# A change to a kernel

A Trainium2 kernel in raw Bass for eight cores. Each change is traced through the code before it is run; then its result is given, and at the end why.

## The inputs

From the reference program:

~~~python
D_MODEL = 1024
BATCH = 8
SEQ = 2048
DEPTH = 4
N_META = 16
EXPAND = 2
D_INNER = EXPAND * D_MODEL
POOL_WINDOWS = (2, 4, 8, 16)
N_POOL_GROUPS = len(POOL_WINDOWS)
POOL_GROUP = D_INNER // N_POOL_GROUPS
GLA_HEADS = 4
GLA_DK_TOTAL = D_INNER // 2
GLA_DK = GLA_DK_TOTAL // GLA_HEADS
GLA_DV = D_INNER // GLA_HEADS
GATE_RANK = 16
GATE_TAU = 16.0
CHUNK = 64
EPS = 1e-6
N_POOL_LAYERS = (DEPTH + 1) // 2
N_GLA_LAYERS = DEPTH // 2
GLA_IN = 2 * GLA_DK_TOTAL + 2 * D_INNER + GATE_RANK
kernel_name = "hybrid_pool_gla_meta_trunk"
def setup_inputs(seed: int = 0) -> dict:
    key = jax.random.key(seed)
    ks = jax.random.split(key, 16)
    f32 = jnp.float32
    nrm = lambda k, shape, s: jax.random.normal(k, shape, f32) * s
    return {
        "x": nrm(ks[0], (BATCH, SEQ, D_MODEL), 1.0),
        "meta": nrm(ks[1], (N_META, D_MODEL), 1.0),
        "final_norm": 1.0 + nrm(ks[2], (D_MODEL,), 0.02),
        "pool_norm": 1.0 + nrm(ks[3], (N_POOL_LAYERS, D_MODEL), 0.02),
        "pool_w_in": nrm(ks[4], (N_POOL_LAYERS, D_MODEL, 2 * D_INNER), D_MODEL ** -0.5),
        "pool_w_grp": nrm(ks[5], (N_POOL_LAYERS, N_POOL_GROUPS, POOL_GROUP, POOL_GROUP), POOL_GROUP ** -0.5),
        "pool_scale": 1.0 + nrm(ks[6], (N_POOL_LAYERS, D_INNER), 0.02),
        "pool_w_out": nrm(ks[7], (N_POOL_LAYERS, D_INNER, D_MODEL), D_INNER ** -0.5),
        "gla_norm": 1.0 + nrm(ks[8], (N_GLA_LAYERS, D_MODEL), 0.02),
        "gla_w_in": nrm(ks[9], (N_GLA_LAYERS, D_MODEL, GLA_IN), D_MODEL ** -0.5),
        "gla_w_gate2": nrm(ks[10], (N_GLA_LAYERS, GATE_RANK, GLA_DK_TOTAL), GATE_RANK ** -0.5),
        "gla_b_gate": nrm(ks[11], (N_GLA_LAYERS, GLA_DK_TOTAL), 0.1),
        "gla_head_norm": 1.0 + nrm(ks[12], (N_GLA_LAYERS, D_INNER), 0.02),
        "gla_w_out": nrm(ks[13], (N_GLA_LAYERS, D_INNER, D_MODEL), D_INNER ** -0.5),
    }
~~~

## The kernel

This version passes the check below. Parts that the changes do not touch are left out, as marked.

~~~python
from contextlib import ExitStack
import heapq
import numpy as np
import concourse.bass as bass
import concourse.mybir as mybir
from concourse.bass_utils import run_bass_kernel_spmd
F32 = mybir.dt.float32
BF16 = mybir.dt.bfloat16
AF = mybir.ActivationFunctionType
ALU = mybir.AluOpType
D = 1024
SEQ = 2048
NMETA = 16
L = SEQ + NMETA
NT = 17
DI = 2048
WINS = (2, 4, 8, 16)
EPS = 1e-6
ENGS = ("pe", "act", "dve", "pool", "sp")
class Buf:
    __slots__ = ("name", "lw", "rd", "psum", "lo", "hi", "phase", "over")
    def __init__(self, name, psum=False, lo=None, hi=None, phase=None):
        self.name = name
        self.lw = None
        self.rd = []
        self.psum = psum
        self.lo, self.hi, self.phase = lo, hi, phase
        self.over = []
class Op:
    __slots__ = ("i", "eng", "fn", "deps", "dur", "tail", "sem", "bytes", "idx", "semval", "done", "prio", "users", "nd", "vc", "start", "lat", "port", "boost")
class Prog:
    SEM = 120.0
    PE_SLACK = 200.0
    DMA_NS_PER_BYTE = 1.0 / 270.0
    DMA_FIX = 2200.0
    def __init__(self):
        self.ops = []
        self.dsems = {}
        self.boost = 0.0
    def _touch(self, op, reads, writes):
        deps = {}
        def need(o, raw):
            if o is None or o is op:
                return
            deps[o.i] = deps.get(o.i, False) or raw
# ... lines 46 to 69 left out
    def _new(self, eng, fn, reads, writes, dur, tail):
        op = Op()
        op.i = len(self.ops)
        op.eng, op.fn, op.dur, op.tail = eng, fn, dur, tail
        op.sem, op.bytes, op.lat, op.port, op.boost = None, 0, 0.0, False, self.boost
        op.prio = (op.i, op.i)
        self.ops.append(op)
        self._touch(op, reads, writes)
        return op
    def op(self, eng, fn, reads, writes, dur, tail=150.0, port=False):
        o = self._new(eng, fn, reads, writes, dur, tail)
        o.port = port
        return o
    def dma(self, queue, sem, fn, reads, writes, nbytes, lat=0.0):
        op = self._new(queue, fn, reads, writes, 570.0 if queue == "pool" else 60.0, 0.0)
        op.lat = lat
        op.sem, op.bytes = sem, nbytes
        self.dsems.setdefault(sem, 0)
        return op
# ... lines 89 to 103 left out
        def release(o):
            t = 0.0
            for d in o.deps:
                do = ops[d]
                lat = self.SEM + (self.PE_SLACK if o.eng == "pe" else 0.0)
                if do.eng == o.eng and do.sem is None:
                    lat = 0.0
                t = max(t, do.done + lat)
            heapq.heappush(future[o.eng], (t, o.prio, o.i))
# ... lines 113 to 232 left out
    def emit(self, nc, E):
        esem = {e: E(nc.semaphore("s_" + e)) for e in ENGS}
        dsem = {s: E(nc.semaphore("d_" + s)) for s in self.dsems}
        block = E(nc.Block())
        def replay(e, h):
            for waits, o in self.q[e]:
                for k, v in waits.items():
                    h.wait_ge(esem[k] if k in esem else dsem[k], v)
                ins = o.fn(h)
                if ins is None:
                    continue
                if o.sem is not None:
                    ins.then_inc(dsem[o.sem], 16)
                else:
                    ins.then_inc(esem[e], 1)
        @block.tensor
        def _(h):
            replay("pe", h)
        @block.scalar
        def _(h):
            replay("act", h)
        @block.vector
        def _(h):
            replay("dve", h)
        @block.gpsimd
        def _(h):
            replay("pool", h)
        @block.sync
        def _(h):
            replay("sp", h)
def host_consts():
    c = np.zeros((128, 512), np.float32)
    c[:, 320:336] = np.tile(np.concatenate([np.triu(np.ones((16, 16), np.float32)), np.zeros((16, 16), np.float32)]), (4, 1))
    c[:, 0:128] = c[:, 128:256] = np.triu(np.ones((128, 128), np.float32))
    inv = np.ones((4, 16), np.float32)
    for g, w in enumerate(WINS):
        for t in range(16):
            inv[g, t] = float(w) / min(t + 1, w)
    c[:, 256:320] = inv.reshape(1, 64)
    return c
BLOCKS = [([0, 1], 0, 144)] + [([2 * k, 2 * k + 1], 144 + 256 * (k - 1), 256) for k in range(1, 8)] + [([16], 1936, 128)]
NB = len(BLOCKS)
BOOST = 8000.0
LAZY = 4
LZ = (1,)
FT = NB - 2
FB = NB - 2
GROUPS = (1, 3, 2, 0)
LAG = {2: 2, 4: 2, 8: 4, 16: 4}
def tile_col0(i):
    return 0 if i == 0 else NMETA + (i - 1) * 128
def free_n(ap):
    n = 1
    for s in ap.shape[1:]:
        n *= s
    return n
def build(n_layers=4):
    nc = bass.Bass("TRN2", target_bir_lowering=False, dynamic_dma_scratch_size=4096)
    dt = lambda name, shape: nc.dram_tensor(name, shape, F32, kind="ExternalInput").ap()
# ... lines 292 to 298 left out
    out = nc.dram_tensor("out", [128, 8 * SEQ], F32, kind="ExternalOutput").ap()
    P = Prog()
    es = ExitStack()
    E = es.enter_context
    sb = lambda name, shape, dtype: E(nc.sbuf_tensor(name, shape, dtype))
    hS = sb("h", [128, 8 * L], F32)
    hB = [hS[:, 8 * c0:8 * (c0 + n)].rearrange("p (k n) -> p k n", k=8) for _, c0, n in BLOCKS]
    hnT = sb("hnT", [128, 8, L], BF16)
    Wt = [[sb("W%d%d" % (s, p), [128, 4096], BF16) for p in range(4)] for s in range(2)]
# ... lines 308 to 315 left out
    gT = sb("gT", [128, 40], F32)
    epsc = sb("epsc", [128, 1], F32)
    Wglr = sb("Wglr", [128, 8, 32], BF16)
    wg2 = sb("wg2", [128, 512], BF16)
# ... lines 320 to 323 left out
    PS = [E(nc.psum_tensor("ps%d" % i, [128, 512], F32)) for i in range(8)]
    bank = [Buf("bank%d" % i, psum=True) for i in range(8)]
    hb = [Buf("h%d" % i) for i in range(NB)]
    hnTb = [Buf("hnT%d" % i) for i in range(NT)]
    Wb = [[[Buf("W%d%d%d" % (s, p, q)) for q in range(4)] for p in range(4)] for s in range(2)]
    b_vec, b_gT = Buf("vec"), Buf("gT")
    b_glrT = [Buf("glrT%d" % i) for i in range(NB)]
    b_wglr, b_wg2 = Buf("wglr"), [Buf("wg2a"), Buf("wg2b")]
    b_sqA = Buf("sqA")
    b_sqh_, b_sql_ = [Buf("sqh0"), Buf("sqh1")], [Buf("sql0"), Buf("sql1")]
    plan = [
        ("Eq", 0, F32, [128, 2, 256]), ("Ek", 2048, F32, [128, 2, 256]),
        ("qe0", 4096, BF16, [128, 2, 256]), ("qe1", 5120, BF16, [128, 2, 256]),
        ("ke0", 6144, BF16, [128, 2, 256]), ("ke1", 7168, BF16, [128, 2, 256]),
        ("kd0", 8192, BF16, [128, 2, 2, 128]), ("kd1", 9216, BF16, [128, 2, 2, 128]),
        ("vb0", 10240, BF16, [128, 512]), ("vb1", 11264, BF16, [128, 512]), ("vb2", 12288, BF16, [128, 512]),
        ("el0", 13312, F32, [128, 2, 2]), ("el1", 13344, F32, [128, 2, 2]),
        ("el2", 13376, F32, [128, 2, 2]), ("el3", 13408, F32, [128, 2, 2]),
        ("U0", 13440, F32, [128, 4, 272]), ("S0", 13440, F32, [128, 512]), ("S1", 15488, F32, [128, 512]),
        ("SB", 17792, F32, [128, 4, 272]), ("la", 17792, F32, [128, 2, 256]), ("Sb00", 19840, BF16, [128, 512]), ("Sb01", 20864, BF16, [128, 512]),
        ("sg0", 22144, F32, [128, 2, 256]), ("gs0", 22144, F32, [128, 2, 256]),
        ("sg1", 24192, F32, [128, 2, 256]), ("gs1", 24192, F32, [128, 2, 256]),
        ("Y0", 26240, BF16, [128, 4, 256]), ("sz0", 26240, BF16, [128, 4, 256]),
        ("Y1", 28288, BF16, [128, 4, 256]), ("sz1", 28288, BF16, [128, 4, 256]),
        ("Y2", 30336, BF16, [128, 4, 256]), ("sz2", 30336, BF16, [128, 4, 256]),
        ("U1", 32384, F32, [128, 4, 272]), ("onesf", 0, F32, [128, 128]), ("sqT", 22144, F32, [128, 8, 128]), ("yt", 32384, F32, [128, 4, 256]),
        ("SA", 36736, F32, [128, 4, 272]), ("o2", 36736, BF16, [128, 4, 128]), ("o2s", 37760, F32, [128, 2, 128]),
        ("rs", 38784, F32, [128, 256]), ("os", 39808, BF16, [128, 256]), ("am0", 40320, BF16, [128, 256]),
        ("am1", 41088, BF16, [128, 256]), ("Sb10", 41600, BF16, [128, 512]), ("Sb11", 42624, BF16, [128, 512]),
    ]
    ARENA = 43648
    arena = sb("arena", [128, ARENA // 4], F32)
    base = nc.sbuf_base - ARENA
    A, T = {}, {}
    for name, lo, dtype, shape in plan:
        size = (2 if dtype == BF16 else 4) * int(np.prod(shape[1:]))
        T[name] = nc.alloc_sbuf_tensor_at(name, shape, dtype, offset=base + lo)
        b = Buf(name, lo=lo, hi=lo + size)
        for c in A.values():
            if b.lo < c.hi and c.lo < b.hi:
                b.over.append(c)
                c.over.append(b)
        A[name] = b
    def mm(reads, writes, lst, side=1):
        dur = 0.0
        for o_, l_, r_, st, sp_ in lst:
            dur += max(28.0, (free_n(r_) / 2.4 + 2.5) / side)
        def fn(e):
            ins = None
            for o_, l_, r_, st, sp_ in lst:
                ins = e.matmul(o_, lhsT=l_, rhs=r_, start=st, stop=sp_)
            return ins
        P.op("pe", fn, reads, writes, dur, 170.0)
    def act(reads, writes, out_, in_, func, scale=1.0, bias=0.0, psum=False):
        dur = free_n(in_) / 1.2 + (165.0 if psum else 200.0)
        for v in (scale, bias):
            if not isinstance(v, float):
                dur += 93.0
        kw = {}
        if not (isinstance(bias, float) and bias == 0.0):
            kw["bias"] = bias
        return P.op("act", lambda e: e.activation(out=out_, in_=in_, func=func, scale=scale, **kw), reads, writes, dur, 60.0)
    def dve_dur(n):
        return n / 0.96 + 150.0
    def stt(reads, writes, out_, a, s, b, op0, op1):
        P.op("dve", lambda e: e.scalar_tensor_tensor(out=out_, in0=a, scalar=s, in1=b, op0=op0, op1=op1),
             reads, writes, dve_dur(free_n(out_)) + (0.0 if isinstance(s, float) else 55.0), 40.0, not any(b_.psum for b_ in reads))
    def tt(eng, reads, writes, out_, a, b, op):
        n = free_n(out_)
        P.op(eng, lambda e: e.tensor_tensor(out=out_, in0=a, in1=b, op=op), reads, writes,
             dve_dur(n) if eng == "dve" else n * 1.95 + 180.0, 60.0, not any(b_.psum for b_ in reads))
    def copy(eng, reads, writes, out_, a):
        n = free_n(out_)
        P.op(eng, lambda e: e.tensor_copy(out=out_, in_=a), reads, writes,
             dve_dur(n) if eng == "dve" else n * 1.0 + 190.0, 60.0, eng == "pool")
    def dma(queue, sem, out_, in_, reads, writes, nbytes):
        P.dma(queue, sem, lambda q: q.dma_start(out=out_, in_=in_), reads, writes, nbytes)
    b_tri, b_iw, b_seg, b_kem, b_mtri = Buf("tri"), Buf("iw"), Buf("seg"), Buf("kem"), Buf("mtri")
    b_ones, b_eps, b_nb = Buf("ones"), Buf("eps"), Buf("nb")
    P.op("dve", lambda e: e.memset(ones[:], 1.0), [], [b_ones], 100.0)
    P.op("dve", lambda e: e.memset(epsc[:], EPS), [], [b_eps], 100.0)
    P.op("pool", lambda e: e.memset(kem[:], 0.0), [], [b_kem], 300.0)
    P.op("pool", lambda e: e.memset(seg[:], 1.0), [], [b_seg], 600.0)
    P.op("pool", lambda e: e.memset(seg[:, :].rearrange("p (s m) -> p s m", s=4)[:, :, 0:1], 0.0), [], [b_seg], 200.0)
    def warm(k):
        mm([b_ones], [bank[0]], [(PS[0][:, 0:128], ones[:], ones[:], True, True) for _ in range(k)])
    pscale = lambda j, c: vec[:, 16 * j + c:16 * j + c + 1]
    hnorm = lambda j, c: vec[:, 32 + 16 * j + c:32 + 16 * j + c + 1]
    def load_x(bi):
        tiles, c0, n = BLOCKS[bi]
        dma("pool", "x%d" % bi, hS[:, 8 * c0:8 * (c0 + n)], x[:, 8 * c0:8 * (c0 + n)], [], [hb[bi]], 128 * 8 * n * 4)
    units = [(li, u) for li in range(n_layers) for u in range(4)]
    def wload(ui, p, c0, c1, dst, name, bufs, after=None):
        op = P.dma("pool", name, lambda q: q.dma_start(out=dst, in_=wpack[ui][:, c0:c1]), [], bufs, 128 * (c1 - c0) * 4)
        if after is not None:
            op.deps[after.i] = True
        return op
    wg_at = {}
    pend = []
    def last_pe():
        return next(o for o in reversed(P.ops) if o.eng == "pe")
    def quarter(ui, p, c, q, dq=None):
        s = ui % 2
        d = q if dq is None else dq
        def go():
            wload(ui, p, c, c + 1024, Wt[s][p][:, 1024 * d:1024 * d + 1024], "W%d%d%d" % (s, p, d), [Wb[s][p][d]], last_pe())
        pend.append((ui, go))
    def pump(k):
        for _ in range(min(k, len(pend))):
            pend.pop(0)[1]()
    def load_unit(ui):
        if ui >= len(units):
            return
        li, u = units[ui]
        s = ui % 2
        W = Wt[s]
        if li % 2 == 0:
            if ui == 0:
                wg_at[ui] = (Wt[1][2][:, 2048:4096], Wb[1][2][2:4])
                load_x(0)
                load_x(1)
                wload(ui, 2, 0, 2048, wg_at[ui][0], "Wg", Wb[1][2][2:4])
                def piece(p, q):
                    wload(ui, p, 4096 * p + 2048 * q, 4096 * p + 2048 * q + 2048, W[p][:, 2048 * q:2048 * q + 2048],
                          "Wi%d%d" % (p, q), Wb[s][p][2 * q:2 * q + 2])
                piece(3, 0)
                piece(3, 1)
                load_x(2)
                piece(1, 0)
                piece(1, 1)
                load_x(3)
                wload(ui, 2, 8192, 12288, W[2][:], "Wi2", Wb[s][2])
                for i in range(4, NB):
                    load_x(i)
            else:
                wg_at[ui] = (W[2][:, 0:2048], Wb[s][2][0:2])
                for q in range(4):
                    quarter(ui, 3, 12288 + 1024 * q, q)
                for q in range(2):
                    quarter(ui, 2, 1024 * q, q)
                for q in range(4):
                    quarter(ui, 1, 4096 + 1024 * q, q)
        else:
            for p in range(4):
                for q in range(4):
                    quarter(ui, p, 4096 * p + 1024 * q, q)
    later = []
    def defer(k, fn):
        later.append([k, fn])
    def slot():
        due = []
        for it in later:
            it[0] -= 1
            if it[0] <= 0:
                due.append(it)
        for it in due:
            later.remove(it)
        for it in due:
            it[1]()
    rot = [0]
    projs = [(0, 1, 2, 3)]
    def proj_bank():
        b = projs[0][rot[0] % len(projs[0])]
        rot[0] += 1
        return b
    orot = [0]
    outs = [(4, 5, 6)]
    def out_bank():
        b = outs[0][orot[0] % len(outs[0])]
        orot[0] += 1
        return b
    statb = [7]
    def fold(ui, part):
        s = ui % 2
        W = Wt[s]
# ... lines 499 to 513 left out
    def fold_later(ui):
        if ui < len(units) and units[ui][0] % 2 == 0:
            for part in range(4):
                defer(part + 1, lambda part=part: fold(ui, part))
    def norm1(bi, eng="pool", after=None, direct=False):
        tiles, c0, n = BLOCKS[bi]
        hts = [hnTb[t_] for t_ in tiles]
# ... lines 521 to 540 left out
    def norm2(li, bi):
        tiles, c0, n = BLOCKS[bi]
        hts = [hnTb[t_] for t_ in tiles]
        k_ = bi % 2
# ... lines 545 to 565 left out
        else:
            a0 = max(c0, NMETA)
            o0 = a0 - c0
            for kc in range(8):
                stt([hb[bi], b_rb, b_gT], [halves[bi][kc // 4] if bi >= FT else hb[bi]], hB[bi][:, kc, o0:n], hB[bi][:, kc, o0:n], gT[:, 32 + kc:33 + kc], r[:, o0:n],
                    ALU.mult, ALU.mult)
                if bi >= FT and kc % 4 == 3:
                    dma("sp", "out%d%d" % (bi, kc // 4), out[:, 8 * (a0 - NMETA):8 * (c0 + n - NMETA)].rearrange("p (k n) -> p k n", k=8)[:, kc - 3:kc + 1, :],
                        hB[bi][:, kc - 3:kc + 1, o0:n], [halves[bi][kc // 4]], [], 128 * 4 * n * 4)
            ov = out[:, 8 * (a0 - NMETA):8 * (c0 + n - NMETA)].rearrange("p (k n) -> p k n", k=8)
            if bi < FT:
                dma("sp", "out%d" % (bi % 4), ov, hB[bi][:, :, o0:n], [hb[bi]], [], 128 * 8 * n * 4)
    def glr_block(bi):
        tiles, c0, n = BLOCKS[bi]
        b = proj_bank() if statb[0] is None else statb[0]
        mm([hnTb[t_] for t_ in tiles] + [b_wglr], [bank[b]],
           [(PS[b][32 * q:32 * q + 32, 0:n], Wglr[:, 2 * q + e_, :], hnT[:, 2 * q + e_, c0:c0 + n], e_ == 0, e_ == 1)
            for e_ in range(2) for q in range(4)], 2)
        act([bank[b]], [b_glrT[bi]], glrT[:, c0:c0 + n], PS[b][:, 0:n], AF.Copy, psum=True)
    def lazy(li, step, second):
        bi = LAZY + step - second
        if li - 1 not in LZ or not LAZY <= bi < NB:
            return
        if second:
            norm2(li, bi)
        else:
            norm1(bi)
    def after_block(li, bi):
        if li in LZ and bi >= LAZY:
            return
        norm1(bi, "pool", None, li == n_layers - 1 and bi >= FB)
        def rest():
            norm2(li + 1 if li + 1 < n_layers else 4, bi)
            if li + 1 < n_layers and (li + 1) % 2 == 1:
                defer(2, lambda: glr_block(bi))
        defer(3, rest)
    def gla_consts(j):
        dma("pool", "wglr", Wglr[:, :, :], wglrp[j].rearrange("p (kc n) -> p kc n", kc=8), [hb[NB - 1]], [b_wglr], 128 * 8 * 32 * 4)
        for hd in range(2):
            load_wg2(j, hd)
    def load_wg2(j, hd):
        k = hd % 2
        dma("pool", "wg2%d" % k, wg2[:, k * 256:(k + 1) * 256], wg2p[j][:, hd * 256:(hd + 1) * 256], [b_wglr], [b_wg2[k]], 128 * 1024)
    def resid(bi, Wo, wb, y, yb, lo):
        tiles, c0, n = BLOCKS[bi]
        w = n - lo
        for g in range(4):
            b = out_bank()
            po = PS[b][:, 0:2 * w].rearrange("p (f m) -> p f m", f=2)
            mm([yb] + wb, [bank[b]],
               [(po[:, f, :], Wo[:, kc, (2 * g + f) * 128:(2 * g + f + 1) * 128], y[:, kc, lo:n], kc == 0, kc == 3)
                for f in range(2) for kc in range(4)])
            hh = hB[bi][:, 2 * g:2 * g + 2, lo:n]
            tt("dve", [bank[b], hb[bi]], [hb[bi]], hh, hh, po, ALU.add)
    def pool_layer(li, ui0):
        j = li // 2
        projs[0] = (0, 1, 2, 3)
        outs[0] = (4, 5, 6)
        statb[0] = 7
        for gi in range(4):
            ui = ui0 + gi
            u = GROUPS[gi]
            w = WINS[u]
            s = ui % 2
            W = Wt[s]
            Wc = W[0][:, :].rearrange("p (kc n) -> p kc n", kc=8)
            Wz = W[1][:, :].rearrange("p (k kc n) -> p k kc n", k=2, kc=8)
            Wo = W[2][:, :].rearrange("p (oc n) -> p oc n", oc=4)
            def pool_block(bi, gi=gi, ui=ui, s=s, Wo=Wo, w=w, u=u, Wc=Wc, Wz=Wz):
                tiles, c0, n = BLOCKS[bi]
                rd = [hnTb[t_] for t_ in tiles]
                Un = "U%d" % ((gi * NB + bi) % 2)
                Uo = "U%d" % ((gi * NB + bi + 1) % 2)
                Yn = "Y%d" % ((gi * NB + bi) % 3)
                U, Up, Y = T[Un], T[Uo], T[Yn]
                def zproj(ks=(0, 1)):
                    for k in ks:
                        b = proj_bank()
                        pz = PS[b][:, 0:2 * n].rearrange("p (f m) -> p f m", f=2)
                        mm(rd + Wb[s][1][2 * k:2 * k + 2], [bank[b]],
                           [(pz[:, f, :], Wz[:, k, kc, f * 128:(f + 1) * 128], hnT[:, kc, c0:c0 + n], kc == 0, kc == 7)
                            for f in range(2) for kc in range(8)])
                        sg = T["sg%d" % k]
                        sgb = A["sg%d" % k]
                        act([bank[b]], [sgb], sg[:, :, 0:n], pz, AF.Exp, scale=-1.0, psum=True)
                        act([sgb], [sgb], sg[:, :, 0:n], sg[:, :, 0:n], AF.Ln, bias=1.0)
                        act([sgb], [sgb], sg[:, :, 0:n], sg[:, :, 0:n], AF.Exp, scale=-1.0)
                        tt("dve", [bank[b], sgb], [A[Yn]], Y[:, 2 * k:2 * k + 2, 0:n], pz, sg[:, :, 0:n], ALU.mult)
                def uproj(ks=(0, 1)):
                    if 0 not in ks:
                        pass
                    elif bi == 0:
                        P.op("pool", lambda e, U=U: e.memset(U[:, :, 0:16], 0.0), [], [A[Un]], 200.0)
                    else:
                        pn = BLOCKS[bi - 1][2]
                        copy("pool", [A[Uo]], [A[Un]], U[:, :, 0:16], Up[:, :, pn:pn + 16])
                    for k in ks:
                        b = proj_bank()
                        pu = PS[b][:, 0:2 * n].rearrange("p (f m) -> p f m", f=2)
                        mm(rd + Wb[s][0], [bank[b]],
                           [(pu[:, f, :], Wc[:, kc, (2 * k + f) * 128:(2 * k + f + 1) * 128], hnT[:, kc, c0:c0 + n], kc == 0, kc == 7)
                            for f in range(2) for kc in range(8)])
                        for f in range(2):
                            act([bank[b], b_vec], [A[Un]], U[:, 2 * k + f, 16:16 + n], pu[:, f, :], AF.Copy,
                                scale=pscale(j, u * 4 + 2 * k + f), psum=True)
                def chain():
                    def finish():
                        resid(bi, Wo, Wb[s][2], Y, A[Yn], 0)
                        if gi == 3:
                            after_block(li, bi)
                        if bi == NB - 1:
                            load_unit(ui + 2)
                    e_ = 16 + n
                    steps = {2: [], 4: [("SA", "U", 14, 1), ("SB", "SA", 16, 2)],
                             8: [("SA", "U", 10, 1), ("SB", "SA", 12, 2), ("SA", "SB", 16, 4)],
                             16: [("SA", "U", 2, 1), ("SB", "SA", 4, 2), ("SA", "SB", 8, 4), ("SB", "SA", 16, 8)]}[w]
                    fin = None
                    for dst, src, a, d in steps:
                        sn = Un if src == "U" else src
                        tt("pool", [A[sn]], [A[dst]], T[dst][:, :, a:e_], T[sn][:, :, a:e_], T[sn][:, :, a - d:e_ - d], ALU.add)
                        fin = dst
                    if w == 2:
                        fin = "SA" if bi % 2 else "SB"
                        tt("pool", [A[Un]], [A[fin]], T[fin][:, :, 16:e_], U[:, :, 15:e_ - 1], U[:, :, 16:e_], ALU.subtract)
                        if bi == 0:
                            P.op("pool", lambda e, fin=fin: e.memset(T[fin][:, :, 16:17], 0.0), [], [A[fin]], 200.0)
                        F = T[fin]
                        stt([A[fin], A[Yn]], [A[Yn]], Y[:, :, 0:n], F[:, :, 16:e_], 0.5, Y[:, :, 0:n], ALU.mult, ALU.mult)
                        defer(LAG[w], finish)
                        return
                    F = T[fin]
                    if bi == 0:
                        iw = invw[:, u * 16:u * 16 + 16].unsqueeze(1).to_broadcast([128, 4, 16])
                        tt("dve", [A[fin], b_iw], [A[fin]], F[:, :, 16:32], F[:, :, 16:32], iw, ALU.mult)
                    stt([A[fin], A[Un]], [A[fin]], F[:, :, 16:e_], F[:, :, 16:e_], 1.0 / w, U[:, :, 16:e_], ALU.mult, ALU.subtract)
                    tt("dve", [A[fin], A[Yn]], [A[Yn]], Y[:, :, 0:n], F[:, :, 16:e_], Y[:, :, 0:n], ALU.mult)
                    defer(LAG[w], finish)
                return zproj, uproj, chain
            if li == 0 and gi == 0:
                norm1(0, "dve")
                norm2(0, 0)
                warm(130)
                norm1(1, "dve")
                norm2(0, 1)
                for part in range(4):
# ... lines 711 to 713 left out
            for bi, (zproj, uproj, chain) in enumerate(parts):
# ... lines 715 to 748 left out
                    fold_later(ui + 1)
                if gi == 1 and bi == 0 and li + 1 < n_layers:
                    gla_consts((li + 1) // 2)
    kds = [[[Buf("kd%d%d%d" % (p_, dc, i_)) for i_ in range(2)] for dc in range(2)] for p_ in range(2)]
    def gla_layer(li, ui0):
        j = li // 2
        last = li == n_layers - 1
        steps = [(hd, bi) for hd in range(4) for bi in range(NB)]
        NS = len(steps)
        la, Eq, Ek = T["la"], T["Eq"], T["Ek"]
        prev_el = [None]
        b_kds = kds
        def offs_of(bi):
            tiles, c0, n = BLOCKS[bi]
            return [(t_, tile_col0(t_) - c0, NMETA if t_ == 0 else 128) for t_ in tiles]
        def weights(hd):
            s = (ui0 + hd) % 2
            W = Wt[s]
            return s, [W[0][:, 0:2048].rearrange("p (kc n) -> p kc n", kc=8), W[0][:, 2048:4096].rearrange("p (kc n) -> p kc n", kc=8),
                       W[1][:, :].rearrange("p (kc n) -> p kc n", kc=8), W[2][:, :].rearrange("p (kc n) -> p kc n", kc=8),
                       W[3][:, :].rearrange("p (oc n) -> p oc n", oc=4)]
        def gates(k_):
            if k_ >= NS:
                return
            hd, bi = steps[k_]
            tiles, c0, n = BLOCKS[bi]
            el, b_el = T["el%d" % (k_ % 4)], A["el%d" % (k_ % 4)]
            gb = proj_bank()
            pg = PS[gb][:, 0:2 * n].rearrange("p (f m) -> p f m", f=2)
            mm([b_glrT[bi], b_wg2[hd % 2]], [bank[gb]],
               [(pg[:, dc, :], wg2[:, (hd % 2) * 256 + dc * 128:(hd % 2) * 256 + (dc + 1) * 128], glrT[:, c0:c0 + n], True, True)
                for dc in range(2)])
            for dc in range(2):
                act([bank[gb], b_nb], [A["la"]], la[:, dc, 0:n], pg[:, dc, :], AF.Exp, scale=-1.0,
                    bias=nbias[:, j * 8 + hd * 2 + dc:j * 8 + hd * 2 + dc + 1], psum=True)
            act([A["la"]], [A["la"]], la[:, :, 0:n], la[:, :, 0:n], AF.Ln, bias=1.0)
            if n == 256:
                P.op("dve", lambda e: e.tensor_tensor_scan(
                    out=Eq[:, :, :].rearrange("p a b -> p (a b)"), data0=seg[:, :], data1=la[:, :, :].rearrange("p a b -> p (a b)"),
                    initial=0.0, op0=ALU.mult, op1=ALU.add), [A["la"], b_seg], [A["Eq"]], 512 * 2 / 0.96 + 154.0, 40.0, True)
            else:
                for dc in range(2):
                    for t_, o, m in offs_of(bi):
                        P.op("dve", lambda e, dc=dc, o=o, m=m: e.tensor_tensor_scan(
                            out=Eq[:, dc, o:o + m], data0=ones[:, 0:m], data1=la[:, dc, o:o + m], initial=0.0, op0=ALU.mult, op1=ALU.add),
                            [A["la"], b_ones], [A["Eq"]], m * 2 / 0.96 + 154.0, 40.0, True)
            act([A["Eq"]], [A["Ek"]], Ek[:, :, 0:n], Eq[:, :, 0:n], AF.Exp, scale=1.0 / 16)
            act([A["Eq"]], [A["Eq"]], Eq[:, :, 0:n], Eq[:, :, 0:n], AF.Exp, scale=-1.0 / 16)
            for k, (t_, o, m) in enumerate(offs_of(bi)):
                copy("pool", [A["Eq"]], [b_el], el[:, :, k:k + 1], Eq[:, :, o + m - 1:o + m])
            if bi == NB - 1 and hd < 2:
                load_wg2(j, hd + 2)
        def qk(k_, which):
            if k_ >= NS:
                return
            hd, bi = steps[k_]
            s, (Wq, Wk, Wv, Wz, Wo) = weights(hd)
            tiles, c0, n = BLOCKS[bi]
            par = k_ % 2
            rd = [hnTb[t_] for t_ in tiles]
            qe, ke, kd = T["qe%d" % par], T["ke%d" % par], T["kd%d" % par]
            b_qe, b_ke = A["qe%d" % par], A["ke%d" % par]
            for dst, bd, Wm in (((ke, b_ke, Wk),), ((qe, b_qe, Wq),))[which]:
                b = proj_bank()
                pq = PS[b][:, 0:2 * n].rearrange("p (f m) -> p f m", f=2)
                mm(rd + Wb[s][0], [bank[b]],
                   [(pq[:, dc, :], Wm[:, kc, dc * 128:(dc + 1) * 128], hnT[:, kc, c0:c0 + n], kc == 0, kc == 7)
                    for dc in range(2) for kc in range(8)])
                if dst is qe:
                    stt([bank[b], A["Eq"]], [bd], qe[:, :, 0:n], pq, 0.0625, Eq[:, :, 0:n], ALU.mult, ALU.mult)
                else:
                    tt("dve", [bank[b], A["Ek"]], [bd], ke[:, :, 0:n], pq, Ek[:, :, 0:n], ALU.mult)
                    for dc in range(2):
                        if n == 256:
                            P.dma("sp", "kd%d%d" % (par, dc), lambda q, dc=dc: q.dma_start_transpose(out=kd[:, dc, :, :], in_=ke[:, dc, :]),
                                  [b_ke], b_kds[par][dc], 65536, 1000.0)
                        elif n == 144:
                            if dc == 0:
                                copy("pool", [b_ke], [b_kem], kem[:, :, :, 0:16], ke[:, :, 0:16].unsqueeze(2).to_broadcast([128, 2, 4, 16]))
                            for i_, src in enumerate((kem[:, dc, :, :].rearrange("p a b -> p (a b)"), ke[:, dc, 16:144])):
                                P.dma("sp", "kd%d%d%d" % (par, dc, i_), lambda q, dc=dc, i_=i_, src=src: q.dma_start_transpose(
                                    out=kd[:, dc, i_:i_ + 1, :], in_=src),
                                    [b_kem if i_ == 0 else b_ke], [b_kds[par][dc][i_]], 32768, 1000.0)
        def v(k_):
            hd, bi = steps[k_]
            s, (Wq, Wk, Wv, Wz, Wo) = weights(hd)
            tiles, c0, n = BLOCKS[bi]
            rd = [hnTb[t_] for t_ in tiles]
            for t_, o, m in offs_of(bi):
                b = proj_bank()
                vn = "vb%d" % (t_ % 3)
                if t_ == 0:
                    mm(rd + Wb[s][1], [bank[b]],
                       [(PS[b][32 * q:32 * q + 32, :], hnT[:, 2 * q + e_, 0:32], Wv[:, 2 * q + e_, :], e_ == 0, e_ == 1)
                        for e_ in range(2) for q in range(4)], 4)
                else:
                    mm(rd + Wb[s][1], [bank[b]],
                       [(PS[b][:, :], hnT[:, kc, c0 + o:c0 + o + 128], Wv[:, kc, :], kc == 0, kc == 7) for kc in range(8)])
                act([bank[b]], [A[vn]], T[vn][:, :], PS[b][:, :], AF.Copy, psum=True)
        def z(k_):
            hd, bi = steps[k_]
            s, (Wq, Wk, Wv, Wz, Wo) = weights(hd)
            tiles, c0, n = BLOCKS[bi]
            rd = [hnTb[t_] for t_ in tiles]
            sz, b_sz = T["sz%d" % (k_ % 3)], A["sz%d" % (k_ % 3)]
            for k in range(2):
                b = proj_bank()
                pz = PS[b][:, 0:2 * n].rearrange("p (f m) -> p f m", f=2)
                mm(rd + Wb[s][2], [bank[b]],
                   [(pz[:, f, :], Wz[:, kc, (2 * k + f) * 128:(2 * k + f + 1) * 128], hnT[:, kc, c0:c0 + n], kc == 0, kc == 7)
                    for f in range(2) for kc in range(8)])
                gs, gsb = T["gs%d" % k], A["gs%d" % k]
                act([bank[b]], [gsb], gs[:, :, 0:n], pz, AF.Exp, scale=-1.0, psum=True)
                act([gsb], [gsb], gs[:, :, 0:n], gs[:, :, 0:n], AF.Ln, bias=1.0)
                act([gsb], [gsb], gs[:, :, 0:n], gs[:, :, 0:n], AF.Exp, scale=-1.0)
                for f in range(2):
                    stt([bank[b], gsb, b_vec], [b_sz], sz[:, 2 * k + f, 0:n], pz[:, f, :], hnorm(j, hd * 4 + 2 * k + f), gs[:, f, 0:n],
                        ALU.mult, ALU.mult)
        def att(k_):
            hd, bi = steps[k_]
            tiles, c0, n = BLOCKS[bi]
            par = k_ % 2
            qe, ke, am, b_am = T["qe%d" % par], T["ke%d" % par], T["am%d" % par], A["am%d" % par]
            todo = [x for x in offs_of(bi) if not (last and x[0] == 0)]
            lhs = lambda t_, o, dc: kem[:, dc, :, :].rearrange("p a b -> p (a b)") if t_ == 0 else ke[:, dc, o:o + 128]
            mm([A["ke%d" % par], A["qe%d" % par]] + ([b_kem] if bi == 0 else []), [bank[3]],
               [(PS[3][:, o:o + m], lhs(t_, o, dc), qe[:, dc, o:o + m], dc == 0, dc == 1) for t_, o, m in todo for dc in range(2)])
            if n == 256:
                tt("dve", [bank[3], b_tri], [b_am], am[:, 0:n], PS[3][:, 0:n], tri[:, 0:n], ALU.mult)
            else:
                for t_, o, m in todo:
                    mk, b_mk = (mtri, b_mtri) if t_ == 0 else (tri, b_tri)
                    tt("dve", [bank[3], b_mk], [b_am], am[:, o:o + m], PS[3][:, o:o + m], mk[:, 0:m], ALU.mult)
        def core(k_, k):
            hd, bi = steps[k_]
            t_, o, m = offs_of(bi)[k]
            par = k_ % 2
            qe, am = T["qe%d" % par], T["am%d" % par]
            b_qe, b_am = A["qe%d" % par], A["am%d" % par]
            sz, b_sz = T["sz%d" % (k_ % 3)], A["sz%d" % (k_ % 3)]
            vn = "vb%d" % (t_ % 3)
            vb = T[vn]
            yt, o2, o2s, os = T["yt"], T["o2"], T["o2s"], T["os"]
            if not (last and t_ == 0):
                po = PS[5][:, 0:4 * m].rearrange("p (f m) -> p f m", f=4)
                lst = []
                sn = ["Sb%d%d" % ((t_ + 1) % 2, dc) for dc in range(2)]
                for ec in range(4):
                    lst.append((po[:, ec, :], vb[:, ec * 128:(ec + 1) * 128], am[:, o:o + m], True, t_ == 0))
                    if t_ > 0:
                        for dc in range(2):
                            lst.append((po[:, ec, :], T[sn[dc]][:, ec * 128:(ec + 1) * 128], qe[:, dc, o:o + m], False, dc == 1))
                mm([A[vn], b_am, b_qe] + ([A[x] for x in sn] if t_ > 0 else []), [bank[5]], lst)
                act([bank[5]], [A["o2"]], o2[:, :, 0:m], po, AF.Square, psum=True)
                tt("dve", [bank[5], b_sz], [A["yt"]], yt[:, :, o:o + m], po, sz[:, :, o:o + m], ALU.mult)
                if not (last and hd == 3 and bi >= FT):
                    tt("pool", [A["o2"]], [A["o2s"]], o2s[:, :, 0:m], o2[:, 0:2, 0:m], o2[:, 2:4, 0:m], ALU.add)
                    tt("pool", [A["o2s"]], [A["os"]], os[:, o:o + m], o2s[:, 0, 0:m], o2s[:, 1, 0:m], ALU.add)
        def rowsum(k_, k):
            hd, bi = steps[k_]
            t_, o, m = offs_of(bi)[k]
            mm([A["o2"], b_ones], [bank[3]], [(PS[3][:, o:o + m], ones[:], T["o2"][:, ec, 0:m], ec == 0, ec == 3) for ec in range(4)])
        def kv(k_, k):
            hd, bi = steps[k_]
            t_, o, m = offs_of(bi)[k]
            if t_ == NT - 1:
                return
            par = k_ % 2
            kd = T["kd%d" % par]
            el, b_el = T["el%d" % (k_ % 4)], A["el%d" % (k_ % 4)]
            vn = "vb%d" % (t_ % 3)
            vb = T[vn]
            for dc in range(2):
                b = out_bank()
                S, b_S = T["S%d" % dc], A["S%d" % dc]
                sn = "Sb%d%d" % (t_ % 2, dc)
                mm([b_kds[par][dc][k], A[vn]], [bank[b]], [(PS[b][:, :], kd[:, dc, k, :], vb[:, :], True, True)])
                if t_ == 0:
                    copy("dve", [bank[b]], [b_S], S[:, :], PS[b][:, :])
                else:
                    pe_, pk_, pb_ = prev_el[0]
                    stt([bank[b], b_S, pb_], [b_S], S[:, :], S[:, :], pe_[:, dc, pk_:pk_ + 1], PS[b][:, :], ALU.mult, ALU.add)
                act([b_S, b_el], [A[sn]], T[sn][:, :], S[:, :], AF.Copy, scale=el[:, dc, k:k + 1])
            prev_el[0] = (el, k, b_el)
        def scale(k_):
            hd, bi = steps[k_]
            tiles, c0, n = BLOCKS[bi]
            lo = NMETA if last and bi == 0 else 0
            sz, b_sz = T["sz%d" % (k_ % 3)], A["sz%d" % (k_ % 3)]
            yt, os, rs = T["yt"], T["os"], T["rs"]
            direct = last and hd == 3 and bi >= FT
            if direct:
                rowsum(k_, len(tiles) - 1)
            else:
                mm([A["os"], b_ones], [bank[3]], [(PS[3][:, lo:n], ones[:], os[:, lo:n], True, True)])
            act([bank[3], b_eps], [A["rs"]], rs[:, lo:n], PS[3][:, lo:n], AF.Ln, scale=1.0 / 512, bias=epsc[:, 0:1], psum=True)
            act([A["rs"]], [A["rs"]], rs[:, lo:n], rs[:, lo:n], AF.Exp, scale=-0.5)
            tt("dve" if direct and bi == NB - 1 else "pool", [A["yt"], A["rs"]], [b_sz], sz[:, :, lo:n], yt[:, :, lo:n],
               rs[:, lo:n].unsqueeze(1).to_broadcast([128, 4, n - lo]), ALU.mult)
        gates(0)
        qk(0, 0)
        slot()
        qk(0, 1)
        gates(1)
        slot()
        projs[0] = (0, 1, 2, 4)
        outs[0] = (6, 7)
        statb[0] = None if last else 3
        for k_, (hd, bi) in enumerate(steps):
            ui = ui0 + hd
            nt = len(BLOCKS[bi][0])
            z(k_)
            slot()
            if hd == 0:
                lazy(li, bi, 1)
                lazy(li, bi, 0)
            att(k_)
            v(k_)
            kv(k_, 0)
            slot()
            core(k_, 0)
            qk(k_ + 1, 0)
            if nt > 1:
                kv(k_, 1)
                if last and hd == 3 and bi >= FT:
                    rowsum(k_, 0)
            qk(k_ + 1, 1)
            slot()
            if nt > 1:
                core(k_, 1)
            gates(k_ + 2)
            defer(1, lambda k_=k_: scale(k_))
            def finish(k_=k_, hd=hd, bi=bi, ui=ui):
                s, (Wq, Wk, Wv, Wz, Wo) = weights(hd)
                resid(bi, Wo, Wb[s][3], T["sz%d" % (k_ % 3)], A["sz%d" % (k_ % 3)], NMETA if last and bi == 0 else 0)
                if hd == 3:
                    after_block(li, bi)
                if bi == NB - 1:
                    load_unit(ui + 2)
            defer(2, finish)
            if last and k_ == NS - 1:
                P.op("dve", lambda e: e.memset(T["onesf"][:], 1.0), [], [A["onesf"]], 150.0)
            pump(2)
            if bi == 4:
                assert len([x for x in pend if x[0] == ui + 1]) <= 8
                fold_later(ui + 1)
            if bi == NB - 1:
                assert not pend
    P.op("act", lambda e: e.activation(out=epsc[:], in_=epsc[:], func=AF.Copy), [b_eps], [b_eps], 100.0)
    dma("sp", "gT", gT[:], gainT[:, :], [], [b_gT], 20480)
    dma("sp", "vec", vec[:], vecp[:, :], [], [b_vec], 40960)
    dma("sp", "cst3", invw[:], cst[:, 256:320], [], [b_iw], 32768)
    warm(140)
    load_unit(0)
    dma("pool", "cst2", tri[:], cst[:, 0:256], [hb[NB - 1]], [b_tri], 131072)
    dma("pool", "cst4", mtri[:], cst[:, 320:336], [hb[NB - 1]], [b_mtri], 8192)
    P.op("dve", lambda e: e.tensor_scalar(out=nbias[:], in0=vec[:, 64:80], scalar1=-1.0, scalar2=None, op0=ALU.mult),
         [b_vec, hb[3]], [b_nb], 100.0)
    load_unit(1)
    for li in range(n_layers):
# ... lines 1009 to 1020 left out
    tail.sem, tail.fn = None, (lambda e: None)
    P.q["sp"].append((fin, tail))
    P.emit(nc, E)
    es.close()
    build.prog = P
    return nc
_NC_CACHE = {}
def prep_inputs(x, meta, final_norm, pool_norm, pool_w_in, pool_w_grp, pool_scale, pool_w_out,
# ... lines 1029 to 1034 left out
    for li in range(4):
        j = li // 2
        for gi in range(4):
            W = wp[4 * li + gi]
# ... lines 1039 to 1076 left out
def tokens_of(o):
    parts = []
    for _, c0, n in BLOCKS:
        a, b = max(c0, NMETA) - NMETA, c0 + n - NMETA
        parts.append(o[:, 8 * a:8 * b].reshape(128, 8, b - a))
    return np.concatenate(parts, axis=2).transpose(2, 1, 0).reshape(SEQ, D)
def kernel(x, meta, final_norm, pool_norm, pool_w_in, pool_w_grp, pool_scale, pool_w_out,
           gla_norm, gla_w_in, gla_w_gate2, gla_b_gate, gla_head_norm, gla_w_out, _n_layers=4, _cores=8):
    shared, xr = prep_inputs(x, meta, final_norm, pool_norm, pool_w_in, pool_w_grp, pool_scale, pool_w_out,
                             gla_norm, gla_w_in, gla_w_gate2, gla_b_gate, gla_head_norm, gla_w_out)
    if _n_layers not in _NC_CACHE:
        _NC_CACHE[_n_layers] = build(_n_layers)
    nc = _NC_CACHE[_n_layers]
    in_maps = [dict(shared, x=xr[b]) for b in range(_cores)]
    res = run_bass_kernel_spmd(nc, in_maps, core_ids=list(range(_cores)))
    return np.stack([tokens_of(res.results[b]["out"]) for b in range(_cores)], axis=0)
~~~

## The check

Each version is built for the chip and then run in the instruction-level simulator with its race detector on. The run must end, and the outputs must be finite and agree with the reference within bounds. A version can fail by a data race, a semaphore race, a deadlock, NaN or inf, wrong values, a read of memory that it has not written, or a refusal by the build. The simulator fills memory that was never written with NaN and refuses most reads of bytes that still belong to an earlier tile.

## Change 1, to the kernel above

~~~diff
--- before.py
+++ after.py
@@ -349,7 +349,12 @@
         ("U1", 32384, F32, [128, 4, 272]), ("onesf", 0, F32, [128, 128]), ("sqT", 22144, F32, [128, 8, 128]), ("yt", 32384, F32, [128, 4, 256]),
         ("SA", 36736, F32, [128, 4, 272]), ("o2", 36736, BF16, [128, 4, 128]), ("o2s", 37760, F32, [128, 2, 128]),
         ("rs", 38784, F32, [128, 256]), ("os", 39808, BF16, [128, 256]), ("am0", 40320, BF16, [128, 256]),
-        ("am1", 41088, BF16, [128, 256]), ("Sb10", 41600, BF16, [128, 512]), ("Sb11", 42624, BF16, [128, 512]),
+        ("am1", 41088, BF16, [128, 256]),
+        ("gs2", 32384, F32, [128, 2, 256]), ("gs3", 34432, F32, [128, 2, 256]),
+        ("sq0", 36736, BF16, [128, 512]), ("y0", 37760, BF16, [128, 512]), ("y1", 38784, BF16, [128, 512]),
+        ("st0", 40832, F32, [128, 1]), ("st1", 40864, F32, [128, 1]),
+        ("yT00", 26240, BF16, [128, 4, 128]), ("yT01", 27264, BF16, [128, 4, 128]), ("yT10", 28288, BF16, [128, 4, 128]),
+        ("yT11", 29312, BF16, [128, 4, 128]), ("yT20", 30336, BF16, [128, 4, 128]), ("yT21", 31360, BF16, [128, 4, 128]), ("Sb10", 41600, BF16, [128, 512]), ("Sb11", 42624, BF16, [128, 512]),
     ]
     ARENA = 43648
     arena = sb("arena", [128, ARENA // 4], F32)
@@ -364,6 +369,7 @@
                 b.over.append(c)
                 c.over.append(b)
         A[name] = b
+    yTT = [nc.alloc_sbuf_tensor_at("yTT%d" % i, [128, 2, 4, 128], BF16, offset=base + 26240 + 2048 * i) for i in range(3)]
     def mm(reads, writes, lst, side=1):
         dur = 0.0
         for o_, l_, r_, st, sp_ in lst:
@@ -612,8 +618,8 @@
         for g in range(4):
             b = out_bank()
             po = PS[b][:, 0:2 * w].rearrange("p (f m) -> p f m", f=2)
-            mm([yb] + wb, [bank[b]],
-               [(po[:, f, :], Wo[:, kc, (2 * g + f) * 128:(2 * g + f + 1) * 128], y[:, kc, lo:n], kc == 0, kc == 3)
+            mm(yb + wb, [bank[b]],
+               [(po[:, f, :], Wo[:, kc, (2 * g + f) * 128:(2 * g + f + 1) * 128], y(kc), kc == 0, kc == 3)
                 for f in range(2) for kc in range(4)])
             hh = hB[bi][:, 2 * g:2 * g + 2, lo:n]
             tt("dve", [bank[b], hb[bi]], [hb[bi]], hh, hh, po, ALU.add)
@@ -670,7 +676,7 @@
                                 scale=pscale(j, u * 4 + 2 * k + f), psum=True)
                 def chain():
                     def finish():
-                        resid(bi, Wo, Wb[s][2], Y, A[Yn], 0)
+                        resid(bi, Wo, Wb[s][2], lambda kc: Y[:, kc, 0:n], [A[Yn]], 0)
                         if gi == 3:
                             after_block(li, bi)
                         if bi == NB - 1:
@@ -761,6 +767,8 @@
         def offs_of(bi):
             tiles, c0, n = BLOCKS[bi]
             return [(t_, tile_col0(t_) - c0, NMETA if t_ == 0 else 128) for t_ in tiles]
+        def tok(bi):
+            return BLOCKS[bi][2] == 256
         def weights(hd):
             s = (ui0 + hd) % 2
             W = Wt[s]
@@ -850,6 +858,18 @@
             s, (Wq, Wk, Wv, Wz, Wo) = weights(hd)
             tiles, c0, n = BLOCKS[bi]
             rd = [hnTb[t_] for t_ in tiles]
+            if tok(bi):
+                for k in range(2):
+                    b = proj_bank()
+                    o = 128 * k
+                    mm(rd + Wb[s][2], [bank[b]], [(PS[b][:, :], hnT[:, kc, c0 + o:c0 + o + 128], Wz[:, kc, :], kc == 0, kc == 7) for kc in range(8)])
+                    gn = "gs%d" % (2 * ((bi + 1) % 2) + k)
+                    gs, gsb = T[gn][:, :, :].rearrange("p a b -> p (a b)"), A[gn]
+                    act([bank[b]], [gsb], gs, PS[b][:, :], AF.Exp, scale=-1.0, psum=True)
+                    act([gsb], [gsb], gs, gs, AF.Ln, bias=1.0)
+                    act([gsb], [gsb], gs, gs, AF.Exp, scale=-1.0)
+                    tt("dve", [bank[b], gsb], [gsb], gs, PS[b][:, :], gs, ALU.mult)
+                return
             sz, b_sz = T["sz%d" % (k_ % 3)], A["sz%d" % (k_ % 3)]
             for k in range(2):
                 b = proj_bank()
@@ -861,9 +881,7 @@
                 act([bank[b]], [gsb], gs[:, :, 0:n], pz, AF.Exp, scale=-1.0, psum=True)
                 act([gsb], [gsb], gs[:, :, 0:n], gs[:, :, 0:n], AF.Ln, bias=1.0)
                 act([gsb], [gsb], gs[:, :, 0:n], gs[:, :, 0:n], AF.Exp, scale=-1.0)
-                for f in range(2):
-                    stt([bank[b], gsb, b_vec], [b_sz], sz[:, 2 * k + f, 0:n], pz[:, f, :], hnorm(j, hd * 4 + 2 * k + f), gs[:, f, 0:n],
-                        ALU.mult, ALU.mult)
+                tt("dve", [bank[b], gsb], [b_sz], sz[:, 2 * k:2 * k + 2, 0:n], pz, gs[:, :, 0:n], ALU.mult)
         def att(k_):
             hd, bi = steps[k_]
             tiles, c0, n = BLOCKS[bi]
@@ -889,6 +907,22 @@
             vn = "vb%d" % (t_ % 3)
             vb = T[vn]
             yt, o2, o2s, os = T["yt"], T["o2"], T["o2s"], T["os"]
+            if tok(bi):
+                sn = ["Sb%d%d" % ((t_ + 1) % 2, dc) for dc in range(2)]
+                mm([A[vn], b_am, b_qe] + [A[x] for x in sn], [bank[5]],
+                   [(PS[5][:, :], am[:, o:o + 128], vb[:, :], True, False)]
+                   + [(PS[5][:, :], qe[:, dc, o:o + 128], T[sn[dc]][:, :], False, dc == 1) for dc in range(2)])
+                st, b_st = T["st%d" % k], A["st%d" % k]
+                P.op("act", lambda e: e.activation(out=T["sq0"][:], in_=PS[5][:, :], func=AF.Square, accum_out=st[:, 0:1]),
+                     [bank[5]], [A["sq0"], b_st], 620.0, 60.0)
+                act([b_st, b_eps], [b_st], st[:, 0:1], st[:, 0:1], AF.Ln, scale=1.0 / 512, bias=epsc[:, 0:1])
+                act([b_st], [b_st], st[:, 0:1], st[:, 0:1], AF.Exp, scale=-0.5)
+                gn = "gs%d" % (2 * ((bi + 1) % 2) + k)
+                y, b_y = T["y%d" % k], A["y%d" % k]
+                stt([bank[5], b_st, A[gn]], [b_y], y[:, :], PS[5][:, :], st[:, 0:1], T[gn][:, :, :].rearrange("p a b -> p (a b)"), ALU.mult, ALU.mult)
+                yn = "yT%d%d" % (k_ % 3, k)
+                P.dma("sp", yn, lambda q: q.dma_start_transpose(out=yTT[k_ % 3][:, k, :, :], in_=y[:, :]), [b_y], [A[yn]], 131072, 200.0)
+                return
             if not (last and t_ == 0):
                 po = PS[5][:, 0:4 * m].rearrange("p (f m) -> p f m", f=4)
                 lst = []
@@ -932,6 +966,8 @@
             prev_el[0] = (el, k, b_el)
         def scale(k_):
             hd, bi = steps[k_]
+            if tok(bi):
+                return
             tiles, c0, n = BLOCKS[bi]
             lo = NMETA if last and bi == 0 else 0
             sz, b_sz = T["sz%d" % (k_ % 3)], A["sz%d" % (k_ % 3)]
@@ -958,6 +994,12 @@
             ui = ui0 + hd
             nt = len(BLOCKS[bi][0])
             z(k_)
+            if bi == 0:
+                s = ui % 2
+                for q in range(4):
+                    wo = Wt[s][3][:, 1024 * q:1024 * q + 1024]
+                    P.op("dve", lambda e, wo=wo, q=q, hd=hd: e.tensor_scalar(out=wo, in0=wo, scalar1=hnorm(j, hd * 4 + q), scalar2=None, op0=ALU.mult),
+                         [Wb[s][3][q], b_vec], [Wb[s][3][q]], 450.0, 40.0)
             slot()
             if hd == 0:
                 lazy(li, bi, 1)
@@ -970,8 +1012,6 @@
             qk(k_ + 1, 0)
             if nt > 1:
                 kv(k_, 1)
-                if last and hd == 3 and bi >= FT:
-                    rowsum(k_, 0)
             qk(k_ + 1, 1)
             slot()
             if nt > 1:
@@ -980,12 +1020,18 @@
             defer(1, lambda k_=k_: scale(k_))
             def finish(k_=k_, hd=hd, bi=bi, ui=ui):
                 s, (Wq, Wk, Wv, Wz, Wo) = weights(hd)
-                resid(bi, Wo, Wb[s][3], T["sz%d" % (k_ % 3)], A["sz%d" % (k_ % 3)], NMETA if last and bi == 0 else 0)
+                n = BLOCKS[bi][2]
+                lo = NMETA if last and bi == 0 else 0
+                if tok(bi):
+                    resid(bi, Wo, Wb[s][3], lambda kc: yTT[k_ % 3][:, :, kc, :], [A["yT%d0" % (k_ % 3)], A["yT%d1" % (k_ % 3)]], 0)
+                else:
+                    sz = T["sz%d" % (k_ % 3)]
+                    resid(bi, Wo, Wb[s][3], lambda kc: sz[:, kc, lo:n], [A["sz%d" % (k_ % 3)]], lo)
                 if hd == 3:
                     after_block(li, bi)
                 if bi == NB - 1:
                     load_unit(ui + 2)
-            defer(2, finish)
+            defer(4 if tok(bi) else 2, finish)
             if last and k_ == NS - 1:
                 P.op("dve", lambda e: e.memset(T["onesf"][:], 1.0), [], [A["onesf"]], 150.0)
             pump(2)
~~~

### Trace

1. The hunks in order.
   - `plan` gains gs2/gs3, sq0, y0/y1, st0/st1 and yT00..yT21, all inside the existing arena.
   - Three `yTT` tensors alias the yT bytes.
   - `resid` takes a list of buffers and a function for its moving operand; the pool call follows suit.
   - `tok(bi)` is true for n == 256, so bi 1..7.
   - `z` gets a token-major branch; the other branch loses `hnorm`.
   - `core` gets a token-major branch with accumulator, normalisation and a transposing DMA on sp.
   - `scale` returns early for tok blocks.
   - A DVE op scales W[3] by `hnorm` once per head at bi 0.
   - The early `rowsum(k_, 0)` goes.
   - `finish` chooses its operand, with delay 4 for tok blocks and 2 otherwise.

2. Bytes. gs2 is 32384..34432 and gs3 34432..36480, over U1 and yt. sq0 is 36736..37760, y0 37760..38784, y1 38784..39808. st0 at 40832 sits after am0 (40320+512=40832), and st1 ends at 40868, below am1 at 41088. yT00 is 26240..27264 and yT01 ends at 28288, together exactly sz0; yTT0 is 2*4*128*2 = 2048 bytes at 26240. The others step by 2048. ARENA does not grow. `c.over.append(b)` registers every overlap in both directions, and yTT is always reached under the yT names.

3. Is the token-major algebra right? `att` leaves keys on partitions and queries in columns. With lhsT `am[:, o:o+128]` and rhs `vb`, the product is [query, 512]; with `qe[:, dc, ...]` and Sb it is again [query, 512]. The first matmul has start True and the next two False, all on bank 5. t_ is at least 2 for tok blocks, so the state exists. z uses `Wz[:, kc, :]`, 512 columns in the same order. y = o * rstd * silu(z), as needed.

4. Where did the head norm go? W[3] viewed as `(oc n)` with n=1024 makes slice 1024*q the chunk kc=q, with feature q*128+p on partition p. `hnorm(j, hd*4+q)` is [128,1] with that meaning. The bi 0 and bi 8 blocks also use this scaled Wo and drop hnorm in z, so it is applied once everywhere. The old product came after the mean square, which takes unscaled o; that still holds.

5. Is W[3] loaded when the scale op is emitted, and only then? For heads 1..3, `assert not pend` at bi 8 of the preceding head forces all loads out first. For hd 0 of a layer the pumps are in `pool_layer`, partly left out. The passing code first reads Wo only in step 1's second slot, so a late quarter would have been harmless before and would now overwrite the scaling. The printed lines do not show one. The previous user of this slot is unit ui-2, whose finishes were emitted in step 1 of head hd-1 at the latest.

6. Delay 4 against delay 2. A step has three `slot()` calls. Block 7 (k=7) finishes at slot 1 of step 9; block 8 (k=8, delay 2) at slot 2 of step 9. Thus `load_unit(ui + 2)` still follows block 7's resid. yT(k%3) is rewritten by core(k+3), after finish(k) at step k+2. The block 8 sz2 of k=8 is next rewritten at k=11. The order holds.

7. gs parity: bi=1 uses gs0/1, bi=2 gs2/3, bi=7 gs0/1. `core(7,1)` reads gs1 before z(8) writes it. yt of bi 0 is read by scale(0) at step 1 slot 1; z(2) writes gs2 later. yt of bi 8 is written after gs2/3's last use at bi 6. y0 and y1 over o2s and rs: scale(0) precedes core(1,0) in program order, and recorded overlaps order them.

8. Does the transpose land as read? The existing kd call maps [128,256] to [128,2,128]; here [128,512] maps to [128,4,128], so yTT[p,k,c,n] holds feature c*128+p of token n. `yTT[...][:, :, kc, :]` is [128,2,128] against an output of [128,256], 256 elements each with stride 512 elements (1024 bytes) between the two halves. Element order matches token order. Whether the builder accepts unlike ranks of equal count is not printed. Both kd and y transposes issue from sp, one stream, which the Trainium skill allows (the corruption needs two streams). bf16 and 32-byte aligned addresses fit.

9. ACT chain: `accum_out=st` followed by Ln and Exp in place on st, then DVE using st as scalar. b_st is named in every read and write list. The Trainium skill warns that an accumulator output read next without a semaphore is stale; the lines that work out the same-engine waits are left out. The old Exp/Ln/Exp chain declares its dependencies the same way. DVE takes one PSUM input and one SBUF input, legal. The lambdas capture variables of their own `core` call, so no late binding.

10. Removed rowsum: it served k=34 only (bi 7, last). That block now takes the accumulator path and scale returns. Block 8 still calls `rowsum(k_, 0)` in scale, reading o2 from core(35,0).

11. Layer boundaries. Finish(34) moves from step 35 to the first slot afterwards, with yT10/yT11 over Y1. In layer 2, block 1 writes Y1. Could zproj(1) be emitted before that slot? The passing scale(35), due at the same slot, reads yt over U1 and os inside SA, so uproj(1) and chain(0) must already follow it unless a drain intervenes. zproj(1) itself lies in left-out lines; this remains open.

12. Final norms: finish(34) calls norm1(7) at drain slot 1 with rest at slot 4; finish(35) calls norm1(8) at slot 2. Earlier norm2(7) preceded norm1(8). sqT is [128,8,128], too narrow for block 7's 256 columns, so a shared use of it by both is not indicated; norm1 is left out. For blocks 1..6 the swap of norm1(bi+1) before norm2(bi) falls on opposite parity.

13. Weighing: no printed line produces a fault. The riskiest new access is the resid read of yTT after the DMA, ordered by `[b_y], [A[yn]]` and the finish's yT reads. Open are, among others, the two boundary orders and the operand rank. The forecast is a pass; failing that, wrong values from a deferred reader placed after an overwrite.

Verdict before the run: it passes the check (chance of passing: 73 in 100).

### Result

The version passed the check. It also gave the right result on a Trainium2 chip.

## Why change 1 passed

A near version read memory that it had not written, or went out of bounds:

~~~text
RuntimeError: Attempt to read data for sbuf tensor yTT1_102 (id: 94) accessed memory that's potentially conflicting with
  - yT10_95 (line 365, 
~~~

From that version to this one:

~~~diff
--- before.py
+++ after.py
@@ -922,5 +922,5 @@
                 stt([bank[5], b_st, A[gn]], [b_y], y[:, :], PS[5][:, :], st[:, 0:1], T[gn][:, :, :].rearrange("p a b -> p (a b)"), ALU.mult, ALU.mult)
                 yn = "yT%d%d" % (k_ % 3, k)
-                P.dma("sp", yn, lambda q: q.dma_start_transpose(out=T[yn][:, :, :], in_=y[:, :]), [b_y], [A[yn]], 131072, 200.0)
+                P.dma("sp", yn, lambda q: q.dma_start_transpose(out=yTT[k_ % 3][:, k, :, :], in_=y[:, :]), [b_y], [A[yn]], 131072, 200.0)
                 return
             if not (last and t_ == 0):
@@ -1032,5 +1032,5 @@
                 if bi == NB - 1:
                     load_unit(ui + 2)
-            defer(2 if tok(bi) else 2, finish)
+            defer(4 if tok(bi) else 2, finish)
             if last and k_ == NS - 1:
                 P.op("dve", lambda e: e.memset(T["onesf"][:], 1.0), [], [A["onesf"]], 150.0)
~~~

The place that could most easily break is the hand-over from the transposing DMA to `resid`. `finish` reads `yTT[k_ % 3][:, :, kc, :]`, one tensor that spans the bytes of both tiles of a block. The DMA keeps this right by writing through the same tensor: `out=yTT[k_ % 3][:, k, :, :]`, with k 0 and 1 filling its two 1024-byte halves.

The near version wrote `T[yn]`, for example yT10, and read yTT1 at the same address. Its message says that the read of `yTT1_102` conflicts with `yT10_95`: the bytes still belonged to the tensor that wrote them. The rule comes from the check and the message, not from a skill page.

Order is a separate matter: `[b_y], [A[yn]]` on the DMA and both yT buffers in the `resid` read list declare the dependency in either version. Those lists do not change the tensor through which the bytes are reached.

The near version also had delay 2 in place of 4. The message does not concern the delay, and the tensor change alone was not run. That the near version's bytes would have been right on the chip is likely, but not run.

The trace in hindsight. Step 8 came nearest, with step 13 naming the `resid` read of yTT as the riskiest access. Both rest on layout and declared order. Step 2 says yTT is "reached under the yT names", which covers the dependency buffers; no step asks whether the tensor written is the tensor read, the near version's fault. 

Recounted and right: 2048 bytes per yTT, slot 1 of step 9 for block 7, slot 2 for block 8, k=34 for the removed rowsum.

Steps 5, 9, 11 and 12 leaned on left-out lines. The pass settles, for this build, the operand rank in step 8 and the boundary orders in steps 11 and 12.

To carry over. When a change lays several tensors over the same bytes, check that each read goes through the tensor that wrote them, as well as that the dependency lists name the right buffers; this simulator refuses most reads through another alias.
